# A change to a kernel

A Trainium2 kernel in raw Bass. Each change is traced through the code before it is run; then its result is given, and at the end why.

## The inputs

From the reference program:

~~~python
D_MODEL = 1024
BATCH = 1
SEQ = 256
DEPTH = 1
CHUNK = 64
N_HEADS = 8
HEAD_DIM = 64
ATTN_WIDTH = N_HEADS * HEAD_DIM
N_IDX_HEADS = 4
IDX_DIM = 64
TOPK_MAX = 256
Q_BLOCK = 128
POOL_WINDOWS = (2, 4, 8, 16)
N_POOL_GROUPS = 4
POOL_WIDTH = 512
POOL_GROUP = POOL_WIDTH // N_POOL_GROUPS
N_BRANCHES = 2
PEER_HEADS = 8
PEER_QDIM = 128
PEER_HALF = PEER_QDIM // 2
N_KEYS = 128
N_EXPERTS = N_KEYS * N_KEYS
PEER_TOPK = 16
TOKEN_BLOCK = 128
EPS = 1e-6
IN_SIZES = (ATTN_WIDTH, HEAD_DIM, HEAD_DIM, N_IDX_HEADS * IDX_DIM, IDX_DIM, N_IDX_HEADS, POOL_WIDTH, N_BRANCHES * D_MODEL)
IN_WIDTH = sum(IN_SIZES)
DEPTH_2 = 2
N_MIXERS = 2
N_A = (DEPTH_2 + 1) // N_MIXERS
N_B = DEPTH_2 // N_MIXERS
S5_WIDTH = D_MODEL
S5_GROUP = 16
S5_GROUPS = S5_WIDTH // S5_GROUP
S5_STATE = 64
S5_CHUNK = 128
S5_DT_MIN = 1e-3
S5_DT_MAX = 1e-1
HEAD_DIM_2 = D_MODEL // N_HEADS
ATTN_WIDTH_2 = N_HEADS * HEAD_DIM_2
MOBA_BLOCK = 256
MOBA_TOPK = 3
ROPE_THETA = 500000.0
ROT_DIM = HEAD_DIM_2 // 4
def setup_inputs(seed=0):
    out = dict(first_inputs(seed))
    for name, value in second_inputs(seed + 1).items():
        if name != "x":
            out[name + "_2"] = value
    return out
def setup_inputs(seed=0):
    import zlib
    import numpy as np
    out = dict(_drawn_inputs(seed))
    spreads = {}
    factors = {'g_norm1': 2.914,
     'g_q': 8.0,
     'g_k': 8.0,
     'g_ik': 4.483,
     'ffn_norm_2': 3.695,
     'mix_norm_2': 6.15,
     's5_a_re_2': 8.0,
     's5_b_re_2': 3.077,
     's5_b_im_2': 3.013,
     's5_c_re_2': 3.144,
     's5_c_im_2': 3.063,
     'moba_q_norm_2': 8.0,
     'moba_k_norm_2': 8.0}
    for name, (base, spread) in spreads.items():
        noise = np.random.default_rng([zlib.crc32(name.encode()), seed]).standard_normal(out[name].shape)
        drawn = base * np.exp(spread * noise) if base else spread * noise
        out[name] = __import__('jax').numpy.asarray(drawn.astype(out[name].dtype))
    for name, factor in factors.items():
        out[name] = (out[name] * factor).astype(out[name].dtype)
    return out
~~~

## The kernel

This version passes the check below. Parts that the changes do not touch are left out, as marked.

~~~python
from contextlib import ExitStack
import numpy as np
import concourse.bass as bass
from concourse import mybir
F32 = mybir.dt.float32
F32R = mybir.dt.float32r
U32 = mybir.dt.uint32
ALU = mybir.AluOpType
ACT = mybir.ActivationFunctionType
AX_X = mybir.AxisListType.X
P = 128
D = 1024
DC = D // P
T = 256
TT = T // P
# ... lines 16 to 18 left out
NH, HD = 8, 64
# ... lines 20 to 23 left out
PH, PK, NKEYS = 8, 16, 128
# ... lines 25 to 28 left out
NUNIT = TT * PH
# ... lines 30 to 33 left out
SG, SP_, SN = 64, 64, 16
# ... lines 35 to 38 left out
NS = 4
SLOT = 3072
# ... lines 41 to 69 left out
UNIT = {(name, i): u for u, (name, i, _) in enumerate(PLAN)}
# ... lines 71 to 92 left out
def build(nc, a, out):
    ctx = ExitStack()
    with ctx:
        def sb(name, shape, dt=F32):
            return ctx.enter_context(nc.sbuf_tensor(name, shape, dt))
        def sem(name):
            return ctx.enter_context(nc.semaphore(name))
        ring_at = -(-nc.sbuf_base // 32) * 32
        ring = sb("ring", [P, NS, SLOT])
        X = sb("X", [P, TT, D])
        XN_at = nc.sbuf_base
        XN = sb("XN", [P, TT, D])
        hT_at = nc.sbuf_base
        hT = sb("hT", [P, DC, T])
        ident = sb("ident", [P, P])
# ... lines 108 to 112 left out
        ada = sb("ada", [P, 6, DC])
        A1 = sb("A1", [P, DC])
        stat = sb("stat", [P, 16])
# ... lines 116 to 119 left out
        dg = act_a.rearrange("p (t k) -> p t k", k=P)
# ... lines 121 to 124 left out
        arena_at = nc.sbuf_base
        arena = sb("arena", [P, 28672])
        def split_at(name, shape, at):
            return nc.alloc_sbuf_tensor_at(name, shape, F32R, offset=at)
# ... lines 129 to 144 left out
        brow = part(0, 4, D)
# ... lines 146 to 162 left out
        ya_hi = split_at("ya_hi", [P, 4, T], arena_at + 4 * 22856)
        yp_hi = split_at("yp_hi", [P, 4, T], arena_at + 4 * 11528)
        y_lo = split_at("y_lo", [P, 2, 4, T], arena_at + 4 * 18760)
        mix_hi = split_at("mix_hi", [P, DC, T], arena_at + 4 * 24904)
        mix_lo = split_at("mix_lo", [P, DC, T], arena_at + 4 * 20808)
        ring_r = split_at("ring_r", [P, NS, SLOT], ring_at)
        up_hi = [split_at(f"up_hi{i}", [P, 2 * D], at) for i, at in
                 enumerate((arena_at + 4 * 4096, arena_at + 4 * 12616, XN_at, arena_at + 4 * 8192))]
        wo_hi_ends = {i: split_at(f"wo_hi{i}", [P, 2 * D], arena_at + 4 * at) for i, at in ((0, 6144), (3, 16712))}
        def up_lo(i, c):
            if i < 2:
                return ring_r[:, UNIT[("up", i)] % NS, c * D:(c + 1) * D]
            return ring_r[:, 2 * (i - 2) + c, 2 * D:3 * D]
        def wo_lo(i):
            return ring_r[:, UNIT[("wo", i)] % NS, 0:2 * D]
        def wo_hi(i, h):
            if i in (1, 2):
# ... lines 180 to 186 stand in the diff
        adar = part(18760, 3, 2 * ADW)
        adar_b = part(0, 2, 2 * ADW)
        acc4 = part(23368, 4, ADW)
        def acc(r):
            if r >= 6:
                return XN[:, r - 6, 0:ADW]
# ... lines 193 to 196 left out
        def ada_words(e):
            return a["ada"][ADA_RING + e // 2][:, (e % 2) * 2 * ADW:(e % 2 + 1) * 2 * ADW]
# ... lines 199 to 209 left out
        ROW_ORDER = (2, 3, 4, 5, 0, 1, 6, 7)
        skd = part(4096, PH, 2 * NKEYS)
        pqT = part(6144, DC, T)
        sco = part(8192, TT, 16, NKEYS)
        cand = part(12288, PK * PK)
        oneh = part(12544, PK, PK)
        ring_tail = ring[:, 2:4, :].rearrange("p a b -> p (a b)")
# ... lines 217 to 224 left out
        crt = part(9216, 2, NPAIR, SN)
        cp_re = part(10240, NPAIR, SN)
# ... lines 227 to 232 stand in the diff
        W_AT, M_AT = (2, 14), ((12, 13), (0, 1))
        decay = (part(26624, NPAIR // 2, HALF), part(14336, NPAIR // 2, HALF))
# ... lines 235 to 245 left out
        mo_hi = split_at("mo_hi", [P, MH, T], arena_at + 4 * 6144)
        mo_lo = split_at("mo_lo", [P, MH, T], arena_at + 4 * 12288)
        MT_BANK = (0, 1, 6, 7)
        H2_BANK = (6, 2)
# ... lines 250 to 278 left out
        PB = [ctx.enter_context(nc.psum_tensor(f"PB{b}", [P, 512], F32)) for b in range(8)]
# ... lines 280 to 286 left out
        w_here = [sem(f"w_here{s}") for s in range(NS)]
        unit_done = sem("unit_done")
        half_done = sem("half_done")
        ident_ready = sem("ident_ready")
        dve_link, act_link, pool_link = sem("dve_link"), sem("act_link"), sem("pool_link")
        ada_full, ada_ready, row1_kept = sem("ada_full"), sem("ada_ready"), sem("row1_kept")
        brow_full, brow_act, brow_dve = sem("brow_full"), sem("brow_act"), sem("brow_dve")
        var_ready, root_ready, rstd_ready = sem("var_ready"), sem("root_ready"), sem("rstd_ready")
        r_full, r_kept, gate_scaled = sem("r_full"), sem("r_kept"), sem("gate_scaled")
        sq_act, dg_ready, h2_ready = sem("sq_act"), sem("dg_ready"), sem("h2_ready")
# ... lines 297 to 303 stand in the diff
        natq_out, nat_out = sem("natq_out"), sem("nat_out")
        hvar_ready, hroot_ready, qk_ready = sem("hvar_ready"), sem("hroot_ready"), sem("qk_ready")
# ... lines 306 to 315 left out
        pq_done = sem("pq_done")
        sc_full, sc_done = sem("sc_full"), sem("sc_done")
# ... lines 318 to 327 left out
        tab_ready, tab_built, decay_ready = sem("tab_ready"), sem("tab_built"), sem("decay_ready")
        u_done, bu_full = sem("u_done"), sem("bu_full")
# ... lines 330 to 335 stand in the diff
        mlg_full, mnm_ready, mexp_done, mp_ready = (sem("mlg_full"), sem("mnm_ready"), sem("mexp_done"), sem("mp_ready"))
        mpt_full, mpt_act, mpt_dve = sem("mpt_full"), sem("mpt_act"), sem("mpt_dve")
        mav_full, mav_act, mav_dve = sem("mav_full"), sem("mav_act"), sem("mav_dve")
        mqT_full, mqT_act, mqT_dve = sem("mqT_full"), sem("mqT_act"), sem("mqT_dve")
        last_half, o_dve = sem("last_half"), sem("o_dve")
# ... lines 341 to 346 left out
        def w_chunk(u, c, k, kn=DC):
            o = (c * kn + k) * P
            return ring[:, u % NS, o:o + P]
        ffn_base = [UNIT[(f"ffn{f}", 0)] for f in range(4)]
        LOOPS = FU // NS
# ... lines 352 to 358 stand in the diff
                return PB[(6, 7, 2, 0)[q]]
            if n == N_S5:
# ... lines 361 to 366 left out
        def _(sp):
            def load(name, n, i0=0):
                for i in range(i0, i0 + n):
# ... lines 370 to 373 left out
                    sp.dma_start(ring[:, u % NS, 0:words], a[name][i]).then_inc(w_here[u % NS], 16)
            def load_ffn(f):
# ... lines 376 to 378 left out
                def one(j, row):
                    sp.dma_start(ring[:, (u0 + j) % NS, :], w[bass.ds(row, P), :]).then_inc(
# ... lines 381 to 418 left out
            for i in (2, 0, 3, 1):
# ... lines 420 to 424 left out
                sp.dma_start(ring[:, u % NS, 0:PLAN[u][2]], a["wo"][i]).then_inc(w_here[u % NS], 16)
            sp.dma_start(skd[:, :, :], a["skd"]).then_inc(sk_here, 16)
# ... lines 427 to 434 left out
            for i in range(12):
                u = UNIT[("qkv", i)]
                sp.wait_ge(unit_done, u - NS + 1)
                sp.dma_start(ring[:, u % NS, 0:PLAN[u][2]], a["qkv"][QKV_PART[i // 2] * 2 + i % 2]).then_inc(w_here[u % NS], 16)
            load("mo", 4)
            load_ffn(3)
            for t in range(TT):
                sp.wait_ge(x_done, 4 * 7 + 2 * t + 2)
                sp.dma_start(out[t * P:(t + 1) * P, :], X[:, t, :]).then_inc(stored, 16)
            sp.wait_ge(stored, 32)
        @block.tensor
        def _(pe):
            def here(u):
                pe.wait_ge(w_here[u % NS], 16 * (u // NS + 1))
# ... lines 449 to 453 left out
            def transposes_scaled(q0, q1):
                for q in range(q0, q1):
# ... lines 456 to 461 left out
                    mm.then_inc(tr_full, 1)
            def transposes_plain(n, then=lambda: None):
                for t in range(TT):
                    for q in range(4):
# ... lines 466 to 471 left out
                        if t:
                            mm.then_inc(tr_full, 1)
                    if t == 0:
                        then()
            def root_row(n, bank):
                pe.wait_ge(dg_ready, DG[n])
# ... lines 478 to 483 left out
            def chunks(name, n, src, banks_free, begun=0):
                for i in range(n):
                    u = UNIT[(name, i)]
                    here(u)
                    for c in range(2):
                        banks_free(2 * i + c)
                        for k in range(begun if i + c == 0 else 0, DC):
                            mm = pe.matmul(PB[c][:, 0:T], lhsT=w_chunk(u, c, k), rhs=src[:, k, :],
                                           start=(k == 0), stop=(k == DC - 1))
                        mm.then_inc(half_done if c == 0 else unit_done, 1)
            products = ((gu_hi, h_hi), (gu_hi, h_lo), (gu_lo, h_hi))
            def split_first(name, n, q):
# ... lines 496 to 498 left out
                for c in range(2):
# ... lines 500 to 505 left out
                    if q == 3:
                        mm.then_inc(half_done if c == 0 else unit_done, 1)
            def split_chunks(name, n, banks_free):
                for i in range(1, n):
                    w_part = SPLIT[(name, i)]
                    pe.wait_ge(pw_lo_done, w_part + 1)
                    for c in range(2):
# ... lines 513 to 518 left out
                        mm.then_inc(half_done if c == 0 else unit_done, 1)
# ... lines 520 to 554 left out
            for i in (2, 3):
                pe.wait_ge(w_here[i], 16)
# ... lines 557 to 570 left out
            ada_columns(1).then_inc(ada_full, 1)
# ... lines 572 to 585 left out
            def gates(i0, i1):
                for i in range(i0, i1):
                    u = UNIT[("zg", i)]
                    here(u)
                    for c in range(2):
# ... lines 591 to 594 left out
                        mm.then_inc(half_done if c == 0 else unit_done, 1)
# ... lines 596 to 667 left out
            for i in range(4):
                pe.wait_ge(w_lo, i + 1)
                for c in range(2):
# ... lines 671 to 673 left out
                    for b, src in ((1, yp_hi), (0, ya_hi)):
                        if dc == 0:
                            pe.wait_ge(y_lo_done, 4 if b else 6)
                        for k in range(4):
                            o = (4 * b + k) * P
                            hi, lo = up_hi[i][:, c * D + o:c * D + o + P], up_lo(i, c)[:, o:o + P]
                            for m, (w, y) in enumerate(((hi, src[:, k, :]), (hi, y_lo[:, b, k, :]), (lo, src[:, k, :]))):
                                mm = pe.matmul(PB[c][:, b * T:(b + 1) * T], lhsT=w, rhs=y,
# ... lines 682 to 692 stand in the diff
                    if t == 0:
                        pe.wait_ge(w_lo, 4 + WO_PART[k])
                        pe.wait_ge(mixT_done, k + 1)
                    hi, lo = wo_hi(i, k - 2 * i), wo_lo(i)[:, (k - 2 * i) * D:(k - 2 * i + 1) * D]
                    for m, (x, w) in enumerate(((mix_hi, hi), (mix_hi, lo), (mix_lo, hi))):
                        for n in range(2):
                            mm = pe.matmul(PB[2 + 2 * t + n][:, :], lhsT=x[:, k, t * P:(t + 1) * P],
                                           rhs=w[:, n * 512:(n + 1) * 512], start=(k == 0 and m == 0),
                                           stop=(k == DC - 1 and m == 2))
                if t:
                    mm.then_inc(unit_done, 1)
                elif i == 3:
                    mm.then_inc(t0_full, 1)
            def norm2_columns():
                pe.wait_ge(mix_sum, 8)
                for j in range(2 * DC):
# ... lines 709 to 717 stand in the diff
                    pe.wait_ge(pq_done, m - 1)
                for k in range(DC):
                    mm = pe.matmul(PB[c][:, 0:P], lhsT=w_chunk(u, c, k), rhs=hT[:, k, t * P:(t + 1) * P],
# ... lines 721 to 727 stand in the diff
                    pe.wait_ge(sc_done, m - 1)
                pe.matmul(PB[6 + h % 2][:, 0:256], lhsT=pqT[:, h, t * P:(t + 1) * P], rhs=skd[:, h, :],
                          start=True, stop=True).then_inc(sc_full, 1)
            for i in range(4):
                out_unit(0, i)
# ... lines 733 to 749 stand in the diff
                if m > 1:
                    key_scores(m - 1)
            key_scores(NUNIT - 1)
# ... lines 753 to 848 left out
            def s5_out(i):
                q = i % 8
                pe.wait_ge(o_ready, i + 1)
# ... lines 852 to 856 left out
                mm.then_inc(y_full, 1)
            def s5_skip(i):
                half, q = i // 8, i % 8
                if i >= 2:
                    pe.wait_ge(y_done, i - 1)
# ... lines 862 to 873 left out
            for i in range(16):
# ... lines 875 to 879 left out
                if i == 15:
                    u = UNIT[("glu", 0)]
                    here(u)
                    pe.wait_ge(y_done, 15)
                    for k in range(DC - 1):
                        pe.matmul(PB[0][:, 0:T], lhsT=w_chunk(u, 0, k), rhs=gT[:, k, :], start=(k == 0), stop=False)
# ... lines 886 to 892 stand in the diff
            def qkv_pair(m, q):
                w_part = SPLIT[("qkv", 2 * m + q // 2)]
                pe.wait_ge(pw_lo_done, w_part + 1)
                for k in (2 * q, 2 * q + 1):
                    for t in range(TT):
                        for p_, (w, h) in enumerate(products):
# ... lines 899 to 909 left out
            for k in range(2):
                mm = pe.transpose(PB[6][:, k * P:(k + 1) * P], rows[:, GAIN_AT[k]:GAIN_AT[k] + MD], ident[:, :])
# ... lines 912 to 980 left out
        def _(dve):
            v = nc.vector
            count = Count()
            def tell(ins, s):
                ins.then_inc(s, 1)
                dve.wait_ge(s, count.up(s))
            def note(ins, s):
                ins.then_inc(s, 1)
                count.up(s)
            def link(ins):
                tell(ins, dve_link)
# ... lines 992 to 1014 left out
            def evac_h(n, scale, shift):
                for q in (0, 2):
                    dve.wait_ge(tr_full, 4 * n + q + 1)
# ... lines 1018 to 1038 left out
            def split_next_block(f):
                dve.wait_ge(gu_hi_done, FU * f + 1)
                v.tensor_tensor(gu_lo[:, 0, :], ring[:, ffn_base[f] % NS, 0:2 * D], gu_hi[:, 0, :].bitcast(F32),
                                ALU.subtract).then_inc(gu_lo_done, 1)
            def trail(name, i):
                p = SPLIT[(name, i)]
                dve.wait_ge(pw_hi_done, p + 1)
                v.tensor_tensor(gu_lo[:, p % 2, :], ring[:, UNIT[(name, i)] % NS, 0:2 * D],
                                gu_hi[:, p % 2, :].bitcast(F32), ALU.subtract).then_inc(pw_lo_done, 1)
# ... lines 1048 to 1051 left out
            def ada_ring(i):
                dve.wait_ge(w_here[i], 16)
                for kk in range(4):
                    ins = v.scalar_tensor_tensor(out=acc(i // 2), in0=ring[:, i, kk * ADW:(kk + 1) * ADW],
# ... lines 1056 to 1058 left out
            def ada_halves(e0, e1, lo=0, hi=ADW):
                for e in range(e0, e1):
                    i = ADA_RING + e // 2
                    dve.wait_ge(adar_here[e % ADA_SLOTS], 16 * (e // ADA_SLOTS + 1))
                    for kk in range(2):
                        k = 4 * (i % 2) + 2 * (e % 2) + kk
                        ins = v.scalar_tensor_tensor(out=acc(i // 2)[:, lo:hi],
# ... lines 1066 to 1152 left out
            dve.wait_ge(ada_full, 1)
# ... lines 1154 to 1160 left out
            dve.wait_ge(tr_full, 4)
# ... lines 1162 to 1182 left out
            for h0, h1, b in ((0, 8, 0), (8, 10, 1), (10, 12, 2)):
                zt = zq[:, :, h0:h1, :]
                gb = rows[:, b * HD:(b + 1) * HD].unsqueeze(1).unsqueeze(1).broadcast_to([P, TT, h1 - h0, HD])
                ins = v.tensor_tensor(zt, zt, gb, ALU.mult)
# ... lines 1187 to 1207 left out
            def keep_rows():
                for n in range(ROWS_DVE):
                    dve.wait_ge(brow_full, n + 1)
                    row, cs = ROW_ORDER[n] // 2, slice(512 * (n % 2), 512 * (n % 2 + 1))
                    if row == 1:
                        ins = v.tensor_copy(brow[:, row, cs], PB[ROW_BANK[n]][:, :])
                    else:
                        dve.wait_ge(g2_kept, 2)
                        ins = v.scalar_tensor_tensor(out=brow[:, row, cs], in0=PB[ROW_BANK[n]][:, :], scalar=1.0,
# ... lines 1217 to 1262 left out
            for t in range(TT):
                dve.wait_ge(y_hi_done, 5 + t)
                at = (slice(None), slice(None), slice(t * P, (t + 1) * P))
# ... lines 1266 to 1276 left out
            def split_wo_half(i, h):
                dve.wait_ge(w_hi, 4 + 2 * (i - 1) + h + 1)
                cs = slice(h * D, (h + 1) * D)
# ... lines 1280 to 1286 left out
            for dc in range(DC):
                i, c = dc // 2, dc % 2
                if c == 0:
                    dve.wait_ge(half_done, HALVES[("up", i)] + 1)
# ... lines 1291 to 1314 left out
            def residual_plain(scale, name, last):
                for t in range(TT):
                    if t == 0:
                        dve.wait_ge(t0_full, T0_ORDER.index(name) + 1)
                    else:
                        dve.wait_ge(unit_done, last + 1)
                    for n in range(2):
                        xs = X[:, t, n * 512:(n + 1) * 512]
                        note(v.scalar_tensor_tensor(out=xs, in0=PB[2 + 2 * t + n][:, :], scalar=scale if scale else stat[:, 12 + t:13 + t],
                                                    in1=xs, op0=ALU.mult, op1=ALU.add), x_done)
                dve.wait_ge(x_done, count.n[x_done.name])
            def wo_residual(t):
# ... lines 1327 to 1331 left out
                for n in range(2):
                    cs = slice(n * 512, (n + 1) * 512)
                    link(v.tensor_tensor(XN[:, t, cs], PB[2 + 2 * t + n][:, :], brow[:, 0, cs], ALU.mult))
                    tell(v.tensor_tensor(X[:, t, cs], X[:, t, cs], XN[:, t, cs], ALU.add), x_done)
            def wo_root(t, squared, var_told, rooted, done):
                c = slice(t, t + 1)
                var, root, r, tmp_ = (stat[:, o + t:o + t + 1] for o in (2, 4, 6, 8))
                dve.wait_ge(squared[0], squared[1])
# ... lines 1340 to 1366 stand in the diff
            def top16(vals, idx, src):
                link(v.max(vals[:, 0:8], src))
# ... lines 1369 to 1373 left out
            def route(k, step):
                t, h = divmod(k, PH)
# ... lines 1376 to 1382 stand in the diff
                elif step == 2:
                    link(v.tensor_tensor(cand[:, :].rearrange("p (x y) -> p x y", y=PK),
# ... lines 1385 to 1387 left out
                    tell(v.tensor_tensor(gate[:, t, h, :], bv[:, h, :], bv[:, h, 0:1].broadcast_to([P, PK]),
                                         ALU.subtract), gx_ready)
# ... lines 1390 to 1427 left out
            def weigh(n, o, gt):
                slot = n % NSLOT
                v.tensor_scalar(diag(n), ident[:, :], gl[:, o:o + 1], gt[:, slot:slot + 1], ALU.mult,
                                ALU.mult).then_inc(diag_done, 1)
            def gathered_singly(g):
                t = g * GRP // NSLOT
                gt = gate[:, t, :, :].rearrange("p h k -> p (h k)")
                for i in range(GRP):
# ... lines 1436 to 1438 left out
                    v.tensor_tensor_reduce(out=u[:, 0, :], in0=u[:, 0, :], in1=XN[:, t, :], scale=1.0, scalar=0.0,
                                           op0=ALU.mult, op1=ALU.add, accum_out=dots[:, o:o + 1]).then_inc(dot_done, 1)
                    dve.wait_ge(gelu_done, NGRP - SINGLES + n - GRP * (NGRP - SINGLES) + 1)
                    weigh(n, o, gt)
            for step in range(4):
# ... lines 1444 to 1450 stand in the diff
            for g in range(2):
                dotted(g)
# ... lines 1453 to 1456 left out
            def routed(g):
                k, step = divmod(g, PK // GRP)
# ... lines 1459 to 1461 left out
                elif k + LEAD < NUNIT:
# ... lines 1463 to 1480 left out
            def ffn(f):
                n, u0, a0 = N_FFN[f], ffn_base[f], FU * f
                def split_gate_up(j, i=0):
                    dve.wait_ge(gu_hi_done, i * NS + (a0 + j + 1))
                    v.tensor_tensor(gu_lo[:, j % 2, :], ring[:, (u0 + j) % NS, 0:2 * D], gu_hi[:, j % 2, :].bitcast(F32),
                                    ALU.subtract).then_inc(gu_lo_done, 1)
                def split_down(j, i=0):
                    dve.wait_ge(dn_hi_done, i * NS + (a0 + j + 1))
                    v.tensor_tensor(dn_lo[:, j % 2, :], ring[:, (u0 + j) % NS, 2 * D:3 * D],
                                    dn_hi[:, j % 2, :].bitcast(F32), ALU.subtract).then_inc(dn_lo_done, 1)
# ... lines 1491 to 1493 left out
                def activation(j, i=0):
# ... lines 1495 to 1502 left out
                    v.tensor_tensor(a_lo[:, j % 2, :], act_a[:, :], a_hi[:, j % 2, :].bitcast(F32),
                                    ALU.subtract).then_inc(a_done, 1)
# ... lines 1505 to 1546 left out
            def s5_tables(j):
# ... lines 1548 to 1580 left out
                elif 18 <= j < 20:
                    b = j - 18
                    pr, cs = slice(64 * b, 64 * b + 64), slice(SN * b, SN * (b + 1))
# ... lines 1584 to 1589 left out
            for c in range(DC):
                if c % 2 == 0 and 2 <= c <= 4:
                    trail("s5in", c // 2 + 1)
                if c % 2 == 0:
                    dve.wait_ge(half_done, HALVES[("s5in", c // 2)] + 1)
# ... lines 1595 to 1598 left out
            at = {}
            def mark(ins):
                ins.then_inc(dve_link, 1)
# ... lines 1602 to 1625 left out
            def sum_im(i):
                im = halves(i)[1]
                dve.wait_ge(dve_link, at["im"])
# ... lines 1629 to 1632 left out
            for i in range(16):
# ... lines 1634 to 1638 left out
                if i >= 2:
                    dve.wait_ge(o_ready, i - 1)
# ... lines 1641 to 1647 left out
                dve.wait_ge(dve_link, max(summed))
# ... lines 1649 to 1655 left out
                for b, vv in ((0, re), (1, im)):
                    ww = s5w[:, W_AT[i % 2] + b, :, :]
                    note(v.tensor_tensor_scan(ww.rearrange("p j s -> p (j s)"), factor,
# ... lines 1659 to 1661 left out
                if i == 15:
                    dve.wait_ge(y_full, 14)
                    dve.wait_ge(w_ready, 32)
# ... lines 1665 to 1671 stand in the diff
                tell(v.tensor_tensor(h_lo[:, c, :], yT[:, c, :], h_hi[:, c, :].bitcast(F32), ALU.subtract), g2_done)
                if c in (4, 6):
                    trail("s5out", c // 2 - 2)
# ... lines 1675 to 1681 left out
            def keep_second_tile(m):
                dve.wait_ge(unit_done, UNIT[("qkv", 2 * m + 1)] + 1)
                tell(v.tensor_scalar(qkv[:, 1, 4 * m:4 * m + 4, :],
                                     PB[3 + 2 * (m % 2)][:, :].rearrange("p (h d) -> p h d", h=4), stat[:, 7:8], None,
                                     ALU.mult), mq_dve)
            def turn_heads(m):
# ... lines 1688 to 1699 left out
                ins = v.tensor_tensor(x2, r[2], r[3], ALU.add)
# ... lines 1701 to 1718 left out
            for m in range(4):
# ... lines 1720 to 1730 left out
                if m == 1:
                    head_roots(0)
                    for part_ in (0, 1):
                        zk = qkv[:, :, 4 * part_:4 * part_ + 4, :]
                        rk = hstat[:, 2, 8 * part_:8 * part_ + 8].rearrange("p (t h) -> p t h", t=TT)
                        ins = v.tensor_tensor(zk, zk, rk.unsqueeze(3).broadcast_to([P, TT, 4, MD]), ALU.mult)
# ... lines 1737 to 1771 left out
            def keep_values(t, bank):
                for r in range(2):
                    dve.wait_ge(mav_act, 2 * t + r + 1)
                    at = (slice(None), slice(4 * r, 4 * r + 4), slice(t * P, (t + 1) * P))
# ... lines 1776 to 1795 left out
        def _(act):
            s = nc.scalar
            count = Count()
            def tell(ins, sm):
                ins.then_inc(sm, 1)
                act.wait_ge(sm, count.up(sm))
            act.dma_start(cols[:, :], a["cols"]).then_inc(cols_here, 16)
            act.dma_start(X[:, :, :], a["x"].rearrange("(t p) d -> p t d", p=P)).then_inc(x_here, 16)
            def lead(name, i, free, count_free):
                u, p = UNIT[(name, i)], SPLIT[(name, i)]
                act.wait_ge(w_here[u % NS], 16 * (u // NS + 1))
                act.wait_ge(free, count_free)
                s.copy(gu_hi[:, p % 2, :], ring[:, u % NS, 0:2 * D]).then_inc(pw_hi_done, 1)
            def split_h(n, root_behind=0):
                for q in range(4):
                    act.wait_ge(tr_full, 4 * n + q + 1)
# ... lines 1812 to 1830 left out
            def evac_h(n, scale, shift):
                for q in (1, 3):
                    act.wait_ge(tr_full, 4 * n + q + 1)
# ... lines 1834 to 1837 left out
            def lead_next_block(f):
                u0 = ffn_base[f]
                act.wait_ge(w_here[u0 % NS], 16 * (u0 // NS + 1))
                act.wait_ge(a_done, FU * f + 1)
                s.copy(gu_hi[:, 0, :], ring[:, u0 % NS, 0:2 * D]).then_inc(gu_hi_done, 1)
# ... lines 1843 to 1856 left out
            act.wait_ge(ada_ready, 2)
# ... lines 1858 to 1861 left out
            def wait_chunk(name, i, c):
                if c == 0:
                    act.wait_ge(half_done, HALVES[(name, i)] + 1)
# ... lines 1865 to 1889 left out
            def split_up(i):
                u = UNIT[("up", i)]
                act.wait_ge(w_here[u % NS], 16 * (u // NS + 1))
                s.copy(up_hi[i][:, :], ring[:, u % NS, 0:2 * D]).then_inc(w_hi, 1)
# ... lines 1894 to 1911 left out
            for n in range(ROWS_DVE, NROW):
                act.wait_ge(brow_full, n + 1)
                row, cs = ROW_ORDER[n] // 2, slice(512 * (n % 2), 512 * (n % 2 + 1))
# ... lines 1915 to 1934 left out
            def split_wo(i):
                u = UNIT[("wo", i)]
                act.wait_ge(w_here[u % NS], 16 * (u // NS + 1))
                if i == 0:
                    s.copy(wo_hi_ends[0][:, :], ring[:, u % NS, 0:2 * D]).then_inc(w_hi, 1)
                else:
                    s.copy(ring_r[:, 0:2, 2 * D:3 * D],
                           ring[:, u % NS, 0:2 * D].rearrange("p (c o) -> p c o", c=2)).then_inc(w_hi, 1)
            def split_wo_half(i, h):
                u = UNIT[("wo", i)]
                act.wait_ge(w_here[u % NS], 16 * (u // NS + 1))
                s.copy(wo_hi(i, h), ring[:, u % NS, h * D:(h + 1) * D]).then_inc(w_hi, 1)
            for dc in range(DC):
                act.wait_ge(mix_sum, dc + 1)
                s.copy(mix_hi[:, dc, :], tmp[:, dc % 2, T:2 * T]).then_inc(mix_hi_done, 1)
# ... lines 1950 to 1955 left out
            for i in (2, 3):
                for h in range(2):
# ... lines 1958 to 1964 stand in the diff
            tell(s.activation(stat[:, 14:15], ones[:, 0:1], ACT.Sqrt), act_link)
            act.wait_ge(x_done, 2)
            tell(s.activation(XN[:, 0, :], X[:, 0, :], ACT.Square, accum_out=stat[:, 0:1]), sq0_act)
            act.wait_ge(var0_ready, 1)
# ... lines 1969 to 1985 stand in the diff
            def gate_exp(k):
                t, h = divmod(k, PH)
                act.wait_ge(gx_ready, k + 1)
                tell(s.activation(gate[:, t, h, :], gate[:, t, h, :], ACT.Exp), ge_done)
# ... lines 1990 to 1993 left out
            for m in range(NUNIT):
# ... lines 1995 to 1997 left out
                if m == 0:
                    keep_scores(0)
                    act.wait_ge(s5p_ready, 1)
                    tell(s.activation(s5p[:, 1, :], s5p[:, 7, :], ACT.Exp), act_link)
                    gate_exp(0)
# ... lines 2003 to 2009 stand in the diff
                    tell(s.activation(stat[:, 5:6], stat[:, 3:4], ACT.Sqrt), root_ready)
                if m in (10, 12):
                    gelus((m - 10) // 2)
            keep_scores(NUNIT - 1)
# ... lines 2014 to 2017 left out
            for g in range(2, NGRP):
# ... lines 2019 to 2025 left out
                if g == 3 or (g % 4 == 2 and g > 2 and g // 4 + LEAD < NUNIT):
                    gate_exp(g // 4 + LEAD)
            def ffn(f):
                n, u0, a0 = N_FFN[f], ffn_base[f], FU * f
                def lead_gate_up(j, i=0):
                    u = u0 + j
                    act.wait_ge(w_here[u % NS], i * 16 + 16 * (u // NS + 1))
                    if a0 + j > 1:
                        act.wait_ge(gu_done, i * NS + (a0 + j - 1))
                    s.copy(gu_hi[:, j % 2, :], ring[:, u % NS, 0:2 * D]).then_inc(gu_hi_done, 1)
                def lead_down(j, i=0):
                    act.wait_ge(unit_done, i * NS + (u0 + j - 1))
                    s.copy(dn_hi[:, j % 2, :], ring[:, (u0 + j) % NS, 2 * D:3 * D]).then_inc(dn_hi_done, 1)
# ... lines 2039 to 2062 left out
            norm(N_S5)
            split_h(N_S5)
            for i in range(2, 4):
                lead("s5in", i, unit_done, UNIT[("s5in", i - 2)] + 1)
            def s5_gelu(i):
                half, q = i // 8, i % 8
                act.wait_ge(y_full, i + 1)
                tell(s.activation(gT[:, q, half * HALF:(half + 1) * HALF], PB[6 + i % 2][:, 0:HALF],
# ... lines 2071 to 2076 stand in the diff
                    act.wait_ge(w_ready, 2 * i + 2)
                    for b in range(2):
# ... lines 2079 to 2088 stand in the diff
            lead("s5out", 3, unit_done, UNIT[("s5out", 1)] + 1)
            act.wait_ge(unit_done, UNIT[("s5out", 2)] + 1)
            lead_next_block(1)
# ... lines 2092 to 2098 left out
            def keep_first_tile(m):
# ... lines 2100 to 2102 left out
                tell(s.activation(qkv[:, 0, 4 * m:4 * m + 4, :],
                                  PB[2 + 2 * (m % 2)][:, :].rearrange("p (h d) -> p h d", h=4), ACT.Copy,
                                  scale=stat[:, 6:7]), mq_act)
# ... lines 2106 to 2129 left out
            def moba_exps(t):
                act.wait_ge(mnm_ready, t + 1)
                for h in range(MH):
                    at = 16 + 8 * (h // 4) + 4 * t + h % 4
# ... lines 2134 to 2160 left out
        def _(pool):
            g = nc.gpsimd
            count = Count()
            def tell(ins, sm):
                ins.then_inc(sm, 1)
                pool.wait_ge(sm, count.up(sm))
            def link(ins):
                tell(ins, pool_link)
# ... lines 2169 to 2188 left out
            for k in range(NUNIT):
                t, h = divmod(k, PH)
                pool.wait_ge(route_ready, k + 1)
                for i in range(PK):
# ... lines 2193 to 2200 left out
                    elif n == 7:
                        pool.wait_ge(unit_done, UNIT[("pq", 1)] + 1)
                    elif n == 10:
                        pool.wait_ge(sc_full, NUNIT)
# ... lines 2205 to 2226 left out
            for i in range(16):
# ... lines 2228 to 2238 left out
                if i >= 2:
                    pool.wait_ge(y_full, i - 1)
# ... lines 2241 to 2249 left out
            pool.wait_ge(o_dve, 1)
            for k in range(2):
                first = GAIN_AT[k]
                for j, (c, o) in enumerate(((0, 0), (1, ROT), (0, ROT), (1, 0))):
                    ins = g.tensor_tensor(gain_rope[:, 4 * k + j, :].rearrange("p (t r) -> p t r", t=TT), rope[:, :, c, :],
# ... lines 2255 to 2263 left out
def layouts(i):
# ... lines 2265 to 2324 left out
    skd = np.zeros((2, HD, PH, 2, NKEYS), np.float32)
# ... lines 2326 to 2344 left out
~~~

## The check

Each version is built for the chip and then run in the instruction-level simulator with its race detector on. The run must end, and the outputs must be finite and agree with the reference within bounds. A version can fail by a data race, a semaphore race, a deadlock, NaN or inf, wrong values, a read of memory that it has not written, or a refusal by the build. The simulator fills memory that was never written with NaN and refuses most reads of bytes that still belong to an earlier tile.

## Change 1, to the kernel above

~~~diff
--- before.py
+++ after.py
@@ -180,7 +180,8 @@
                 return ring_r[:, 2 * (i - 1) + h, 2 * D:3 * D]
             return wo_hi_ends[i][:, h * D:(h + 1) * D]
         WO_PART = (1, 1, 2, 2, 3, 4, 5, 6)
-        HEADS = (tuple(range(8)), (2, 3, 4, 5, 0, 1, 6, 7))
+        QUERIES = tuple((0, h) for h in range(7)) + tuple((1, h) for h in (2, 3, 4, 5)) + ((0, 7),) + tuple(
+            (1, h) for h in (0, 1, 6, 7))
         tmp = part(26952, 2, 512)
         rcnt = part(26952, 4, T)
         wgrp = part(27976, 4, P)
@@ -227,6 +228,9 @@
         cp_im = part(10752, NPAIR, SN)
         CC = part(11264, 3, NPAIR, 2 * SN)
         gT = part(8192, DC, T)
+        glu_hi = [split_at(f"glu_hi{i}", [P, 2 * D], arena_at + 4 * at) for i, at in enumerate((0, 2048, 12288), 1)]
+        g_hi = split_at("g_hi", [P, DC, T], arena_at + 4 * 4096)
+        g_lo = split_at("g_lo", [P, DC, T], arena_at + 4 * 10240)
         rrow = XN[:, 1, 0:T]
         dskip = XN[:, 0, :].rearrange("p (c k) -> p c k", k=P)
         s5w = part(16384, 16, 4, HALF)
@@ -297,7 +301,6 @@
         t0_full = sem("t0_full")
         w_hi, w_lo = sem("w_hi"), sem("w_lo")
         sq0_act, var0_ready, root0_ready = sem("sq0_act"), sem("var0_ready"), sem("root0_ready")
-        c2_full, c2_kept, hx_ready = sem("c2_full"), sem("c2_kept"), sem("hx_ready")
         h1_act, h1_dve = sem("h1_act"), sem("h1_dve")
         pq_full = sem("pq_full")
         tr_full, hT_dve, hT_act = sem("tr_full"), sem("hT_dve"), sem("hT_act")
@@ -330,6 +333,7 @@
         w_ready, o_ready, y_full, y_done = sem("w_ready"), sem("o_ready"), sem("y_full"), sem("y_done")
         last_kept, dskip_ready = sem("last_kept"), sem("dskip_ready")
         sig_done, g2_done = sem("sig_done"), sem("g2_done")
+        glu_hi_done, glu_lo_done = sem("glu_hi_done"), sem("glu_lo_done")
         mq_act, mq_dve = sem("mq_act"), sem("mq_dve")
         mconst_ready = sem("mconst_ready")
         mg_full, mg_ready = sem("mg_full"), sem("mg_ready")
@@ -352,7 +356,7 @@
         N_FFN, N_S5, N_MOBA = (2, 4, 5, 7), 3, 6
         SPLIT_NORM = 2
         T0_ORDER = ("wo", "ffn0", "s5out", "ffn1", "ffn2", "mo", "ffn3")
-        DG = {2: 1, N_S5: 2, 4: 3, 5: 4, 7: 5}
+        DG = {2: 3, N_S5: 4, 4: 5, 5: 6, 7: 7}
         R_DONE = {2: 1, N_S5: 2, 4: 3, 5: 4, 7: 5}
         def tr_bank(n, q):
             if n < SPLIT_NORM:
@@ -682,11 +686,12 @@
                                                start=(k == 0 and m == 0), stop=(k == 3 and m == 2))
                     mm.then_inc(half_done if c == 0 else unit_done, 1)
             def h2_transposes(t):
+                pe.wait_ge(dg_ready, t + 1)
                 for r in range(2):
-                    pe.wait_ge(hx_ready, 2 * t + r + 1)
                     for j in range(4):
-                        mm = pe.transpose(PB[H2_BANK[t] + r][:, j * P:(j + 1) * P],
-                                          XN[:, t, (4 * r + j) * P:(4 * r + j + 1) * P], ident[:, :])
+                        mm = pe.matmul(PB[H2_BANK[t] + r][:, j * P:(j + 1) * P],
+                                       lhsT=X[:, t, (4 * r + j) * P:(4 * r + j + 1) * P], rhs=dg[:, t, :],
+                                       start=True, stop=True)
                     mm.then_inc(tr_full, 1)
             def out_unit(t, i):
                 for k in (2 * i, 2 * i + 1):
@@ -709,9 +714,9 @@
                     row, dc = 1 + j // DC, j % DC
                     mm = pe.matmul(PB[1][:, j:j + 1], lhsT=brow[:, row, dc * P:(dc + 1) * P], rhs=ident[:, 0:1],
                                    start=True, stop=True)
-                mm.then_inc(c2_full, 1)
+                mm.then_inc(ada_full, 1)
             def project(m):
-                t, h = m // PH, HEADS[m // PH][m % PH]
+                t, h = QUERIES[m]
                 u, c = UNIT[("pq", h // 2)], h % 2
                 here(u)
                 if m >= 2:
@@ -721,7 +726,7 @@
                                    start=(k == 0), stop=(k == DC - 1))
                 mm.then_inc(unit_done if t and c else pq_full, 1)
             def key_scores(m):
-                t, h = m // PH, HEADS[m // PH][m % PH]
+                t, h = QUERIES[m]
                 pe.wait_ge(sk_here, 16)
                 pe.wait_ge(pq_done, m + 1)
                 if m >= 2:
@@ -733,17 +738,17 @@
             out_unit(1, 0)
             norm2_columns()
             h2_transposes(0)
+            out_unit(1, 1)
             pe.wait_ge(h1_act, 4)
             pe.wait_ge(h1_dve, 4)
             project(0)
             key_scores(0)
-            for i in range(1, 4):
-                out_unit(1, i)
-            pe.wait_ge(c2_kept, 1)
+            out_unit(1, 2)
+            out_unit(1, 3)
             for m in range(1, NUNIT):
                 if m == 6:
                     h2_transposes(1)
-                if m == PH:
+                if m == 7:
                     pe.wait_ge(h1_act, 8)
                     pe.wait_ge(h1_dve, 8)
                 project(m)
@@ -886,7 +891,21 @@
                     pe.wait_ge(o_dve, 1)
                 s5_out(i)
             pe.wait_ge(y_done, 16)
-            chunks("glu", 4, gT, lambda c: pe.wait_ge(sig_done, c - 1) if c >= 2 else None, begun=DC - 1)
+            chunks("glu", 1, gT, lambda c: None, begun=DC - 1)
+            for i in range(1, 4):
+                u = UNIT[("glu", i)]
+                pe.wait_ge(glu_lo_done, (1, 10, 11)[i - 1])
+                for c in range(2):
+                    pe.wait_ge(sig_done, 2 * i + c - 1)
+                    for k in range(DC):
+                        if i == 1 and c == 0:
+                            pe.wait_ge(glu_lo_done, k + 2)
+                        o = (c * DC + k) * P
+                        w_hi_, w_lo_ = glu_hi[i - 1][:, o:o + P], ring_r[:, u % NS, o:o + P]
+                        for m, (w, h) in enumerate(((w_hi_, g_hi), (w_hi_, g_lo), (w_lo_, g_hi))):
+                            mm = pe.matmul(PB[c][:, 0:T], lhsT=w, rhs=h[:, k, :], start=(k == 0 and m == 0),
+                                           stop=(k == DC - 1 and m == 2))
+                    mm.then_inc(half_done if c == 0 else unit_done, 1)
             natural_split("s5out", h_hi, h_lo, lambda k: pe.wait_ge(g2_done, k + 1))
             ffn(1)
             ffn(2)
@@ -1340,27 +1359,24 @@
                 tell(v.tensor_scalar(var, stat[:, c], 1.0 / D, EPS, ALU.mult, ALU.add), var_told)
                 dve.wait_ge(rooted[0], rooted[1])
                 newton(r, root, var, tmp_, done)
-            def scaled(t):
-                for r in range(2):
-                    cs = slice(512 * r, 512 * (r + 1))
-                    note(v.tensor_scalar(XN[:, t, cs], X[:, t, cs], stat[:, 6 + t:7 + t], None, ALU.mult), hx_ready)
+            def h2_diagonal(t):
+                tell(v.tensor_scalar(dg[:, t, :], ident[:, :], stat[:, 6 + t:7 + t], None, ALU.mult), dg_ready)
             def h2_row(t):
-                dve.wait_ge(hx_ready, 2 * t + 2)
-                dve.wait_ge(tr_full, 4 + 2 * t + 2)
-                link(v.tensor_tensor(XN[:, t, :], XN[:, t, :], brow[:, 2, :], ALU.mult))
+                link(v.scalar_tensor_tensor(out=XN[:, t, :], in0=X[:, t, :], scalar=stat[:, 6 + t:7 + t],
+                                            in1=brow[:, 2, :], op0=ALU.mult, op1=ALU.mult))
                 tell(v.tensor_tensor(XN[:, t, :], XN[:, t, :], brow[:, 1, :], ALU.add), h2_ready)
             def keep_columns():
-                dve.wait_ge(c2_full, 1)
-                tell(v.tensor_copy(ada[:, 3:5, :].rearrange("p a b -> p (a b)"), PB[1][:, 0:2 * DC]), c2_kept)
+                dve.wait_ge(ada_full, 2)
+                tell(v.tensor_copy(ada[:, 3:5, :].rearrange("p a b -> p (a b)"), PB[1][:, 0:2 * DC]), ada_ready)
             def keep_h2(t):
                 dve.wait_ge(tr_full, 4 + 2 * t + 2)
                 for j in range(4):
                     tell(v.tensor_scalar(hT[:, 4 + j, t * P:(t + 1) * P], PB[H2_BANK[t] + 1][:, j * P:(j + 1) * P],
                                          ada[:, 4, 4 + j:5 + j], ada[:, 3, 4 + j:5 + j], ALU.mult, ALU.add), h1_dve)
             wo_residual(0)
+            wo_root(0, (sq0_act, 1), var0_ready, (root0_ready, 1), dve_link)
+            h2_diagonal(0)
             keep_columns()
-            wo_root(0, (sq0_act, 1), var0_ready, (root0_ready, 1), dve_link)
-            scaled(0)
             keep_h2(0)
             for step in range(2, 7):
                 s5_grids(step)
@@ -1376,7 +1392,7 @@
                 hs = slice(h * PK, (h + 1) * PK)
                 if step < 2:
                     if step == 0:
-                        dve.wait_ge(sc_done, NUNIT if t else k + 1)
+                        dve.wait_ge(sc_done, QUERIES.index((t, h)) + 1)
                     half = 2 * h + step
                     top16(tv[:, half, :], ti[:, half, :], sco[:, t, half, :])
                     link(v.tensor_copy(tif[:, half, :], ti[:, half, :]))
@@ -1444,7 +1460,7 @@
                 route(0, step)
             wo_residual(1)
             wo_root(1, (sq_act, 2), var_ready, (root_ready, 2), rstd_ready)
-            scaled(1)
+            h2_diagonal(1)
             h2_row(0)
             keep_h2(1)
             h2_row(1)
@@ -1665,7 +1681,19 @@
                     wr, wi = (s5w[:, W_AT[1] + b, :, :] for b in range(2))
                     v.tensor_tensor(s5w[:, 10, :, :], wr, es, ALU.mult)
                     tell(v.tensor_tensor(s5w[:, 11, :, :], wi, ec, ALU.mult), o_dve)
+            def split_glu(i):
+                u = UNIT[("glu", i)] % NS
+                dve.wait_ge(glu_hi_done, (1, 10, 11)[i - 1])
+                note(v.tensor_tensor(ring_r[:, u, 0:2 * D], ring[:, u, 0:2 * D], glu_hi[i - 1][:, :].bitcast(F32),
+                                     ALU.subtract), glu_lo_done)
+            split_glu(1)
+            dve.wait_ge(y_full, 16)
             for c in range(DC):
+                dve.wait_ge(glu_hi_done, c + 2)
+                note(v.tensor_tensor(g_lo[:, c, :], gT[:, c, :], g_hi[:, c, :].bitcast(F32), ALU.subtract), glu_lo_done)
+            for c in range(DC):
+                if c in (1, 3):
+                    split_glu(2 + c // 2)
                 dve.wait_ge(sig_done, c + 1)
                 link(v.tensor_tensor(yT[:, c, :], yT[:, c, :], gT[:, c, :], ALU.mult))
                 link(v.tensor_copy(h_hi[:, c, :], yT[:, c, :]))
@@ -1958,7 +1986,7 @@
                     split_wo_half(i, h)
             def keep_h2(t):
                 act.wait_ge(tr_full, 4 + 2 * t + 1)
-                act.wait_ge(c2_kept, 1)
+                act.wait_ge(ada_ready, 3)
                 for j in range(4):
                     tell(s.activation(hT[:, j, t * P:(t + 1) * P], PB[H2_BANK[t]][:, j * P:(j + 1) * P], ACT.Identity,
                                       bias=ada[:, 3, j:j + 1], scale=ada[:, 4, j:j + 1]), h1_act)
@@ -1969,17 +1997,15 @@
             tell(s.activation(stat[:, 4:5], stat[:, 2:3], ACT.Sqrt), root0_ready)
             keep_h2(0)
             def keep_query(m):
-                t, at = divmod(m, PH)
-                h = HEADS[t][at]
-                if t == 0:
-                    act.wait_ge(pq_full, at + 1)
-                elif at % 2 == 0:
-                    act.wait_ge(pq_full, PH + at // 2 + 1)
+                t, h = QUERIES[m]
+                units = sum(t_ and h_ % 2 for t_, h_ in QUERIES[:m + 1])
+                if t and h % 2:
+                    act.wait_ge(unit_done, UNIT[("pq", units - 1)] + 1)
                 else:
-                    act.wait_ge(unit_done, UNIT[("pq", at // 2)] + 1)
+                    act.wait_ge(pq_full, m + 1 - units)
                 tell(s.copy(pqT[:, h, t * P:(t + 1) * P], PB[h % 2][:, 0:P]), pq_done)
             def keep_scores(m):
-                t, h = m // PH, HEADS[m // PH][m % PH]
+                t, h = QUERIES[m]
                 act.wait_ge(sc_full, m + 1)
                 tell(s.copy(sco[:, t, 2 * h:2 * h + 2, :], PB[6 + h % 2][:, 0:256].rearrange("p (b k) -> p b k", b=2)),
                      sc_done)
@@ -2003,7 +2029,7 @@
                     tell(s.activation(stat[:, 14:15], ones[:, 0:1], ACT.Sqrt), act_link)
                 elif m > 1:
                     keep_scores(m - 1)
-                if m == 3:
+                if m == 4:
                     act.wait_ge(x_done, 4)
                     tell(s.activation(XN[:, 1, :], X[:, 1, :], ACT.Square, accum_out=stat[:, 1:2]), sq_act)
                     act.wait_ge(var_ready, 2)
@@ -2071,6 +2097,13 @@
                                   ACT.Gelu_apprx_tanh), y_done)
             for q in range(DC):
                 tell(s.activation(dskip[:, q, :], ident[:, :], ACT.Copy, scale=col("d_skip")[:, q:q + 1]), dskip_ready)
+            def split_glu(i):
+                u = UNIT[("glu", i)]
+                act.wait_ge(w_here[u % NS], 16 * (u // NS + 1))
+                s.copy(glu_hi[i - 1][:, :], ring[:, u % NS, 0:2 * D]).then_inc(glu_hi_done, 1)
+            def round_g(c):
+                act.wait_ge(y_done, 9 + c)
+                s.copy(g_hi[:, c, :], gT[:, c, :]).then_inc(glu_hi_done, 1)
             for i in range(16):
                 q = i % 8
                 if i < 8:
@@ -2079,10 +2112,22 @@
                         tell(s.copy(s5p[:, 14 + b, 4 * q:4 * q + 4], s5w[:, W_AT[i % 2] + b, :, HALF - 1]), last_kept)
                 if i >= 1:
                     s5_gelu(i - 1)
+                if i >= 12:
+                    if i == 12:
+                        act.wait_ge(o_ready, 12)
+                        split_glu(1)
+                    round_g(i - 12)
+            for c in range(4, 7):
+                round_g(c)
             s5_gelu(15)
+            round_g(7)
             for c in range(DC):
                 wait_chunk("glu", c // 2, c % 2)
                 tell(s.activation(yT[:, c, :], PB[c % 2][:, 0:T], ACT.Sigmoid), sig_done)
+                if c in (0, 1):
+                    act.wait_ge(o_dve, 1)
+                    act.wait_ge(y_full, 16)
+                    split_glu(2 + c)
                 if c in (4, 6):
                     lead("s5out", c // 2 - 2, y_full, 16)
             lead("s5out", 2, unit_done, UNIT[("s5out", 0)] + 1)
~~~

### Trace

**Step 1. Hunks in order.**
- `HEADS` becomes `QUERIES`, 16 pairs (t, h).
- New tensors: `glu_hi` x3 at words 0, 2048, 12288; `g_hi` at 4096; `g_lo` at 10240.
- `c2_full`, `c2_kept`, `hx_ready` go; `glu_hi_done`, `glu_lo_done` come; `DG` shifts by 2.
- `h2_transposes` becomes a matmul of X by `dg[:, t, :]`; columns use `ada_full`/`ada_ready`.
- `project`, `key_scores`, `keep_query`, `keep_scores`, `route` use `QUERIES` (PB0/PB1, PB6/PB7, `pq_full`, `pq_done`, `sc_full`, `sc_done`).
- PE order: `out_unit(1, 1..3)` around the first query; the h1 wait moves from m = 8 to m = 7.
- `glu` units 1..3 become three-product splits.
- DVE: `h2_diagonal`, fused `h2_row`, `split_glu`, `g_lo`. ACT: Square moved to m = 4, `split_glu`, `round_g`.

**Step 2. The query order by hand.** m: 0..6 gives (0,0)..(0,6); 7 gives (1,2); 8 (1,3); 9 (1,4); 10 (1,5); 11 (0,7); 12 (1,0); 13 (1,1); 14 (1,6); 15 (1,7). Parities of h are 0,1,0,1,0,1,0,**0**,1,0,1,**1**,0,1,0,1. The old order alternated everywhere (…6,7,2,3…). Now m = 6, 7 are both even and m = 10, 11 are both odd.

**Step 3. Counts in `keep_query`.** m = 7: `units` = 0, waits `pq_full` 8; eight increments have been given. m = 8: `units` = 1, waits `unit_done` of pq 0 plus 1, the first pq unit count. m = 9: 10 - 1 = 9, right. m = 11: 12 - 2 = 10, right. m = 14: 15 - 3 = 12, right. m = 15: `units` = 4, the last pq count. The counts close. (0,7) reads pq unit 3, whose last user (1,7) comes later, and (1,3), (1,5), (1,1), (1,7) keep the old t = 1 order, so slot release order is unchanged.

**Step 4. Does the PSUM bank guard in `project` survive two equal parities?** The bank is `PB[c]`, `c = h % 2`, guarded by `pe.wait_ge(pq_done, m - 1)`. That value means queries 0..m-2 are copied out, which suffices only when m-1 used the other bank.
- m = 5: h = 5, PB1, wait 4, query 3 kept. Fine.
- m = 7: PB0, wait 6, queries 0..5 kept. Query 6 also sits in PB0 and needs `pq_done` 7. The added `pe.wait_ge(h1_act, 8)` at m = 7 may cover it if ACT runs `keep_h2(1)` after `keep_query(6)`; that placement is in left-out lines (1995 to 1997), so this instance stays undecided.
- m = 11: PB1, wait 10, queries 0..9 kept. Query 10 also sits in PB1 and needs `pq_done` 11.

**Step 5. Does something else order m = 11?** The PE loop is `project(m)` and then `key_scores(m - 1)`. Before `project(11)` stand `project(10)` and `key_scores(9)`, whose waits are `pq_done` 10 and `sc_done` 8. `here(u)` concerns pq unit 3, already seen at m = 6. The wait for `pq_done` 11 is in `key_scores(10)`, issued after `project(11)`. ACT can read PB1 with `s.copy(pqT[:, h, ...], PB[h % 2][:, 0:P])` for query 10 only after `project(10)` ends, just when the PE can start `project(11)` with `start=(k == 0)` on the same columns. Nothing orders the write after the read. The Trainium skill's PSUM page states that a TensorE write and a ScalarE read of one bank and quadrant must be guarded by a semaphore.

**Step 6. The score banks.** `key_scores` writes `PB[6 + h % 2]` after `sc_done` m - 1. For m = 7: PB6, `sc_done` 6 and `pq_done` 8, while scores 6 are in PB6 too and need `sc_done` 7. ACT at m = 7 runs `keep_query(7)`, giving `pq_done` 8, and only afterwards `keep_scores(6)` through `elif m > 1`. `project(8)` waits for `pq_done` 7 only. The PE may write PB6 before or during the copy of scores 6. For m = 11: PB7 with `sc_done` 10, and scores 10 in PB7 need 11. The same gap; the h1 wait at m = 7 lies before `key_scores(6)` and cannot cover either.

**Step 7. Is there an earlier failure in the new h2 path?** `dg_ready` reaches 1 from `h2_diagonal(0)`, 2 from `h2_diagonal(1)`; `DG[2]` = 3 follows. `h2_transposes(0)` reads `dg[:, 0]` after 1. The operands are fp32 SBUF with an fp32 PSUM output, legal. `ada_ready` had 2 before (`act.wait_ge(ada_ready, 2)`) and `keep_columns` makes it 3, which ACT's `keep_h2` awaits. `h2_row` no longer reads a scaled XN but overwrites it from X. For t = 1 the Square into `XN[:, 1, :]` is followed by `wo_root`'s wait on `sq_act` 2, so it is ordered. For t = 0 `sq0_act` does the same.

**Step 8. Can the moved waits stop the run?** ACT's Square at m = 4 needs `x_done` 4, hence all `out_unit(1, i)`, which the PE issues before the m = 1 loop. DVE reaches `wo_residual(1)` after `route(0, …)`, which needs `sc_done` 1, and `key_scores(0)` is earlier on the PE. At m = 7 the PE needs ACT's `keep_h2(1)`. If ACT placed that at m = 8 there would be a cycle with `keep_query(7)`; the lines are left out, so no finding rests there.

**Step 9. The glu part.** `glu_hi_done`: 1, then `round_g` 0..7 to 9, then 10 and 11. `glu_lo_done`: 1, eight `g_lo` to 9, then 10 and 11. The PE waits 1, k + 2, 10, 11 match. PB0/PB1 reuse: i = 1, c = 0 waits `sig_done` 1; i = 3, c = 1 waits 6; chunk 7 reuses chunk 5's bank, so 6 is right. DVE `split_glu(2)` at c = 1 waits for 10, which ACT gives after sigmoid 0, with no cycle. `g_lo` at 10240..12287 overlays `cp_im` and `CC`; it is written after `y_full` 16. `glu_hi[2]` ends at 14336, where `decay[1]` starts. Earlier tenants of 0..8191 are in left-out lines.

**Step 10. Weighing.** The semaphore counts and the arithmetic hold, so finite correct values are likely where timing is kind. The guards m - 1 assume alternating banks, and `QUERIES` breaks that at 6/7 and 10/11. The score pair 6/7 in PB6 is the first pair fully decided by printed lines, then the query and score pairs 10/11. The lack of ordering exists on every schedule. The forecast is a PSUM data race between PE and ACT; a deadlock from the unseen `keep_h2(1)` placement is the lesser possibility.

Verdict before the run: it fails with a data race (chance of passing: 6 in 100).

### Result

The version failed with a data race.

~~~text
PsumBankConflict: PSUM bank conflict (core 0): PE WRITE(PB0) and the earlier Activation READ(PB0) both use PSUM bank 0, partitions 0-31, and nothing orders them: the earlier instruction is Activation instruction #126 and engine PE is only synchronized with Activation instructions through #125.
Prior Instruction I-10136 : ACT TensorCopy wait:S[pq_full]>=7 out=[dt.float32@arena_set+7680:[[28672, 128], [1, 128]]] in=[dt.float32@PB0_set:[[512, 128], [1, 128]]]  update:S[pq_done]++1
Current Instruction I-1353 :  PE Matmult wait:S[pq_done]>=6 out=[dt.float32@PB0_set:[[512, 128], [1, 128]]] in=[dt.float32@hT_set+128:[[2048, 128], [1, 128]], dt.float32@ring_set+6144:[[12288, 128], [1, 128]]] start_tensor_calc=True stop_tensor_calc=False tile_size=(128, 128) tile_position=(0, 0) 
~~~

## Trying a fix

Steps 4 to 6 found it: the write is `project(7)`, whose guard is `pq_done` 6; Activation #126 is `keep_query(6)`, waiting `pq_full` 7. The h1 wait ends at #125. Banks must alternate by m in both pairs, so the m - 1 guards suffice without longer waits.

~~~diff
--- before.py
+++ after.py
@@ -723,5 +723,5 @@
                     pe.wait_ge(pq_done, m - 1)
                 for k in range(DC):
-                    mm = pe.matmul(PB[c][:, 0:P], lhsT=w_chunk(u, c, k), rhs=hT[:, k, t * P:(t + 1) * P],
+                    mm = pe.matmul(PB[m % 2][:, 0:P], lhsT=w_chunk(u, c, k), rhs=hT[:, k, t * P:(t + 1) * P],
                                    start=(k == 0), stop=(k == DC - 1))
                 mm.then_inc(unit_done if t and c else pq_full, 1)
@@ -732,5 +732,5 @@
                 if m >= 2:
                     pe.wait_ge(sc_done, m - 1)
-                pe.matmul(PB[6 + h % 2][:, 0:256], lhsT=pqT[:, h, t * P:(t + 1) * P], rhs=skd[:, h, :],
+                pe.matmul(PB[6 + m % 2][:, 0:256], lhsT=pqT[:, h, t * P:(t + 1) * P], rhs=skd[:, h, :],
                           start=True, stop=True).then_inc(sc_full, 1)
             for i in range(4):
@@ -2004,9 +2004,9 @@
                 else:
                     act.wait_ge(pq_full, m + 1 - units)
-                tell(s.copy(pqT[:, h, t * P:(t + 1) * P], PB[h % 2][:, 0:P]), pq_done)
+                tell(s.copy(pqT[:, h, t * P:(t + 1) * P], PB[m % 2][:, 0:P]), pq_done)
             def keep_scores(m):
                 t, h = QUERIES[m]
                 act.wait_ge(sc_full, m + 1)
-                tell(s.copy(sco[:, t, 2 * h:2 * h + 2, :], PB[6 + h % 2][:, 0:256].rearrange("p (b k) -> p b k", b=2)),
+                tell(s.copy(sco[:, t, 2 * h:2 * h + 2, :], PB[6 + m % 2][:, 0:256].rearrange("p (b k) -> p b k", b=2)),
                      sc_done)
             def gate_exp(k):
~~~

Query m now reuses the bank of query m - 2, whose copy is exactly what `pq_done` m - 1 counts; `sc_done` does the same for the scores. Writer and reader change together, the weight chunk still follows h, and no count moves. The last two queries keep their banks. The risk is a later fault in the glu split, whose arena words had earlier tenants in left-out lines; passing is somewhat likelier than not. Chance of passing: 70 in 100.

The patched version passed the check.

The run confirms that `project`, `key_scores`, `keep_query` and `keep_scores` still agree on the bank, as they did before the patch; the patched version was not run on a chip. The patch cures the fault, adds no wait and keeps the whole change. That the h1 wait ends at #125 is only likely, since it rests on where left-out lines place `keep_h2(1)`. Longer guards at the repeated banks were another place to mend. The score hunks were not tested alone.

## Why change 1 failed

A guard of m - 1 proves steps 0 to m - 2 drained, which by itself protects a bank only if step m - 1 used the other one. `HEADS` alternated the parity of h at every step, so `c = h % 2` alternated the banks too; `QUERIES` dropped that.

Results on a chip could be wrong. The Trainium skill's PSUM page says that a TensorE write meeting a ScalarE read in one bank and quadrant raises `PSUM_COLLISION`, with mostly wrong reads. An overwrite before the copy would lose query 6.

The trace in hindsight. The forecast of a data race was right. Steps 2 and 4 hold the deciding rule, and step 5 applied it at m = 11. Step 10 overstates one thing: it calls the score pairs 6/7 and 10/11 decided by printed lines, while step 6 relied on where `keep_query` stands in ACT's loop, which is in left-out lines.

Step 4 left m = 7 undecided because the placement of `keep_h2(1)` was left out. The message settles it: the h1 wait does not cover query 6. The possible cycle in step 8 did not arise, since the patched version ran to its end. The run of the failing version stopped before the score gap at 6/7 and the gaps at 10/11, so no run showed them alone. Step 9 says that the earlier tenants of words 0 to 8191 are in left-out lines, which is false of some: `brow` at word 0, `skd` at 4096 and `pqT` at 6144 are printed. The check found no fault there in the patched version.

To carry over. When a change reorders work over two buffers used in turn, such as two PSUM banks, list the buffer of every step: a wait that proves steps up to m - 2 drained is enough only if step m - 1 used the other buffer or something else orders step m - 1 first.
